# A change to a kernel

A Trainium2 kernel in Tile. Each change is traced through the code before it is run; then its result is given, and at the end why.

## The inputs

From the reference program:

~~~python
D_MODEL = 1024
BATCH = 1
SEQ = 1024
DEPTH = 2
MIX_WIDTH = D_MODEL
CONV_CH = MIX_WIDTH // 2
CONV_WIDTH = 31
SG_CH = MIX_WIDTH - CONV_CH
SG_HEADS = 4
SG_HEAD_DIM = SG_CH // SG_HEADS
SG_CHUNK = 128
IN_AB = 2 * CONV_CH + 2 * SG_CH
DIFF_HEAD_DIM = 64
DIFF_HEADS = D_MODEL // (2 * DIFF_HEAD_DIM)
Q_BLOCK = 128
N_BUCKETS = 32
MAX_DISTANCE = 128
D_FF = 4 * D_MODEL
N_EVEN = (DEPTH + 1) // 2
N_ODD = DEPTH // 2
RMS_EPS = 1e-6
LN_EPS = 1e-5
SUBLN_EPS = 1e-5
kernel_name = "hybrid_conv_gmlp_diffattn_adaln_encoder"
_drawn_inputs = setup_inputs
def setup_inputs(seed: int = 0) -> dict:
    key = jax.random.key(seed)
    ks = iter(jax.random.split(key, 40))
    nrm = lambda shape, s: jax.random.normal(next(ks), shape, jnp.float32) * s
    gain = lambda shape: 1.0 + nrm(shape, 0.02)
    D = D_MODEL
    return {
        "x": nrm((BATCH, SEQ, D), 1.0),
        "c": nrm((BATCH, D), 1.0),
        "mix_norm_g": gain((DEPTH, D)),
        "mix_mod_w": nrm((DEPTH, D, 3 * D), 0.5 * D ** -0.5),
        "mix_mod_b": nrm((DEPTH, 3 * D), 0.02),
        "ab_w_in": nrm((N_EVEN, D, IN_AB), D ** -0.5),
        "conv_w": nrm((N_EVEN, CONV_WIDTH, CONV_CH), CONV_WIDTH ** -0.5),
        "conv_b": nrm((N_EVEN, CONV_CH), 0.02),
        "conv_ln_g": gain((N_EVEN, CONV_CH)),
        "conv_ln_b": nrm((N_EVEN, CONV_CH), 0.02),
        "sg_ln_g": gain((N_EVEN, SG_CH)),
        "sg_ln_b": nrm((N_EVEN, SG_CH), 0.02),
        "sg_w": nrm((N_EVEN, SG_HEADS, SG_CHUNK, SG_CHUNK), SG_CHUNK ** -0.5),
        "sg_b": nrm((N_EVEN, SG_HEADS, SG_CHUNK), 0.02),
        "ab_w_out": nrm((N_EVEN, MIX_WIDTH, D), MIX_WIDTH ** -0.5),
        "attn_w_qkv": nrm((N_ODD, D, 3 * D), D ** -0.5),
        "lam_q1": nrm((N_ODD, DIFF_HEAD_DIM), 0.1),
        "lam_k1": nrm((N_ODD, DIFF_HEAD_DIM), 0.1),
        "lam_q2": nrm((N_ODD, DIFF_HEAD_DIM), 0.1),
        "lam_k2": nrm((N_ODD, DIFF_HEAD_DIM), 0.1),
        "subln_g": gain((N_ODD, 2 * DIFF_HEAD_DIM)),
        "attn_w_out": nrm((N_ODD, D, D), D ** -0.5),
        "rel_bias_table": nrm((N_BUCKETS, DIFF_HEADS), 0.2),
        "mlp_norm_g": gain((DEPTH, D)),
        "mlp_mod_w": nrm((DEPTH, D, 3 * D), 0.5 * D ** -0.5),
        "mlp_mod_b": nrm((DEPTH, 3 * D), 0.02),
        "mlp_w1": nrm((DEPTH, D, D_FF), D ** -0.5),
        "mlp_w2": nrm((DEPTH, D_FF, D), D_FF ** -0.5),
        "final_norm_g": gain((D,)),
    }
def setup_inputs(seed=0):
    import zlib
    import numpy as np
    out = dict(_drawn_inputs(seed))
    spreads = {}
    factors = {'mix_norm_g': 8.0,
     'conv_b': 64.0,
     'conv_ln_g': 64.0,
     'conv_ln_b': 64.0,
     'sg_ln_g': 8.0,
     'sg_ln_b': 8.0,
     'sg_b': 8.0,
     'lam_q1': 3.654,
     'lam_q2': 5.672,
     'lam_k2': 4.53,
     'subln_g': 64.0,
     'rel_bias_table': 28.517,
     'mlp_norm_g': 4.735,
     'final_norm_g': 7.55}
    for name, (base, spread) in spreads.items():
        noise = np.random.default_rng([zlib.crc32(name.encode()), seed]).standard_normal(out[name].shape)
        drawn = base * np.exp(spread * noise) if base else spread * noise
        out[name] = __import__('jax').numpy.asarray(drawn.astype(out[name].dtype))
    for name, factor in factors.items():
        out[name] = (out[name] * factor).astype(out[name].dtype)
    return out
~~~

## The kernel

This version passes the check below. Parts that the changes do not touch are left out, as marked.

~~~python
import math
from contextlib import ExitStack
import numpy as np
import concourse.bass as bass
import concourse.tile as tile
from concourse import mybir
from concourse._compat import with_exitstack
F32 = mybir.dt.float32
F32R = mybir.dt.float32r
AF = mybir.ActivationFunctionType
ALU = mybir.AluOpType
SB = bass.MemoryType.SB
PSUM = bass.MemoryType.PSUM
DRAM = bass.MemoryType.DRAM
P = 128
D = 1024
T = 1024
KT = D // P
C = 512
NC = T // C
H = 8
FF = 4096
NBLK = 8
LAM_INIT = 0.8 - 0.6 * math.exp(-0.3)
RMS_EPS = 1e-6
LN_EPS = 1e-5
TAPS = 31
PAD = TAPS // 2
DVE_TAPS = 21
V_MIXG, V_MLPG, V_FING = 0, 16, 32
V_MODB = 40
V_CW = V_MODB + 96
V_CB = V_CW + 124
V_CLG, V_CLB = V_CB + 4, V_CB + 8
V_SLG, V_SLB = V_CB + 12, V_CB + 16
V_SUB = V_CB + 20
NV = V_SUB + 1
@with_exitstack
def trunk(ctx: ExitStack, tc: tile.TileContext, t_in, out):
    nc = tc.nc
    dve, act, pool, pe, sp = nc.vector, nc.scalar, nc.gpsimd, nc.tensor, nc.sync
    def f32(ap):
        return ap.bitcast(F32)
    def opened(**kw):
        return tc.tile_pool(reuse_waits="tile", **kw)
    const = ctx.enter_context(tc.tile_pool(name="const", bufs=1))
    dram = ctx.enter_context(tc.tile_pool(name="dram", bufs=1, space=DRAM))
    wp = ctx.enter_context(tc.tile_pool(name="wp", bufs=3))
    hp = ctx.enter_context(tc.tile_pool(name="hp", bufs=1))
    tmp = ctx.enter_context(tc.tile_pool(name="tmp", bufs=1))
    small = ctx.enter_context(tc.tile_pool(name="small", bufs=6))
    NOSYNC = mybir.DependencyInfo(mybir.DependencyClass.NoSync, mybir.DependencyReason.DATA)
    vec = const.tile([P, NV], F32, name="vec")
    mod = const.tile([P, 96], F32, name="mod")
    gA = const.tile([P, 32], F32, name="gA")
    ident = const.tile([P, P], F32, name="ident")
    ones_r = const.tile([P, P], F32R, name="ones_r")
    one = tmp.tile([P, P], F32, name="one", tag="sq", bufs=2)
    pool.memset(one, 1.0)
    dve.tensor_copy(out=ones_r, in_=one)
    ones = f32(ones_r)
    eps_r = const.tile([P, 1], F32, name="eps_r")
    eps_l = const.tile([P, 1], F32, name="eps_l")
    pool.memset(eps_r, RMS_EPS)
    pool.memset(eps_l, LN_EPS)
    def load(dst, src):
        sp.dma_start(out=dst, in_=src)
    psb = []
    def bank():
        return psb[-1].tile([P, C], F32, name="ps", tag="mm")
    later = []
    def soon(fn, tiles=2):
        later.append([tiles, fn])
    def tick(n=1):
        for e in later:
            e[0] -= n
        while later and later[0][0] < 0:
            later.pop(0)[1]()
    def prep(src, own=None):
        raw = wp.tile([P, D], F32, name="raw", tag="raw", bufs=3)
        load(raw, src)
        hi = (own or wp).tile([P, D], F32R, name="whi", tag="whi", bufs=1 if own else 3)
        lo = (own or wp).tile([P, D], F32R, name="wlo", tag="wlo", bufs=1 if own else 3)
        act.copy(out=hi, in_=raw)
        pool.tensor_tensor(out=lo, in0=raw, in1=f32(hi), op=ALU.subtract)
        return hi, lo
    class Stream:
        def __init__(self, srcs, ahead=2):
            self.srcs, self.ahead, self.got, self.n = srcs, ahead, {}, 0
        def get(self, i):
            while self.n < min(len(self.srcs), i + 1 + self.ahead):
                self.got[self.n] = prep(self.srcs[self.n])
                self.n += 1
            return self.got[i]
    def mm3(ps, wh, wl, ah, al, first, last):
        pe.matmul(ps, wh, ah, start=first, stop=False)
        pe.matmul(ps, wh, al, start=False, stop=False)
        pe.matmul(ps, wl, ah, start=False, stop=last)
    def kcol(k):
        return slice(k * P, (k + 1) * P)
    condp = ExitStack()
    cond = condp.enter_context(tc.tile_pool(name="cond", bufs=1, side="right"))
    cact = cond.tile([P, D], F32, name="cact")
    load(cact, bass.AP(t_in["c"].tensor, t_in["c"].offset, [[0, P], [1, D]]))
    csig = wp.tile([P, D], F32, name="raw", tag="raw", bufs=3)
    act.activation(out=csig, in_=cact, func=AF.Sigmoid)
    dve.tensor_tensor(out=cact, in0=cact, in1=csig, op=ALU.mult)
    def mod_unit(d, n, on_dve, after=None):
        raw = cond.tile([P, D], F32, name="mraw", tag="mraw", bufs=2)
        load(raw, t_in["modw"][d, n])
        acc = mod[:, d * 24 + n:d * 24 + n + 1]
        if on_dve:
            dve.tensor_tensor_reduce(out=raw, in0=raw, in1=cact, op0=ALU.mult, op1=ALU.add,
                                     scale=1.0, scalar=0.0, accum_out=acc)
        else:
            m = pool.tensor_tensor(out=raw, in0=raw, in1=cact, op=ALU.mult)
            if after is not None:
                tc.add_manual_dep(m.ins, after.ins.name, NOSYNC, reason="in the background")
            act.activation(out=raw, in_=raw, func=AF.Copy, accum_out=acc)
    G_COL = [V_MIXG, V_MLPG, V_MIXG + 8, V_MLPG + 8]
    def mod_fin(d, n0, n1):
        cols = slice(d * 24 + n0, d * 24 + n1)
        vb = slice(V_MODB + d * 24 + n0, V_MODB + d * 24 + n1)
        dve.tensor_tensor(out=mod[:, cols], in0=mod[:, cols], in1=vec[:, vb], op=ALU.add)
        if 8 <= n0 < 16:
            a, b = n0 - 8, n1 - 8
            dve.scalar_tensor_tensor(out=gA[:, d * 8 + a:d * 8 + b], in0=mod[:, cols], scalar=1.0,
                                     in1=vec[:, G_COL[d] + a:G_COL[d] + b], op0=ALU.add, op1=ALU.mult)
    def shift(d, m):
        return mod[:, d * 24 + m:d * 24 + m + 1]
    def gate(d, m):
        return mod[:, d * 24 + 16 + m:d * 24 + 17 + m]
    def gcol(d, m):
        return gA[:, d * 8 + m:d * 8 + m + 1]
    def vcol(v):
        return vec[:, v:v + 1]
    background = []
    def bg(n=1):
        for _ in range(n):
            if background:
                background.pop(0)()
    def queue_mod(d, groups, after=None):
        for n0 in groups:
            for n in range(n0, n0 + 8):
                on_dve = d == 0 or d == 1 and n % 2 == 0
                background.append(lambda d=d, n=n, on_dve=on_dve: mod_unit(d, n, on_dve, after))
            background.append(lambda d=d, n0=n0: mod_fin(d, n0, n0 + 8))
    def pin(after):
        t = act.preload_act_table_set("natural_log_exp_and_others")
        tc.add_manual_dep(t.ins, after.ins.name, NOSYNC, reason="table load")
        return t
    def rstd_of(ps, n, eps_t, width=C, after=None):
        ln = tmp.tile([P, C], F32, name="ln", tag="ln")[:, :width]
        with ExitStack() as st:
            if after is not None:
                st.enter_context(tc.issue_after(pin(after).ins))
            act.activation(out=ln, in_=ps, func=AF.Ln, scale=1.0 / n, bias=eps_t)
        r = tmp.tile([P, C], F32, name="r", tag="r", bufs=2)[:, :width]
        act.activation(out=r, in_=ln, func=AF.Exp, scale=-0.5)
        v = tmp.tile([P, C], F32, name="v", tag="ht", bufs=3)[:, :width]
        dve.tensor_scalar(out=v, in0=ps, scalar1=1.0 / n, scalar2=eps_t, op0=ALU.mult, op1=ALU.add)
        t = ln
        dve.tensor_tensor(out=t, in0=r, in1=r, op=ALU.mult)
        dve.scalar_tensor_tensor(out=t, in0=t, scalar=-0.5, in1=v, op0=ALU.mult, op1=ALU.mult)
        dve.scalar_tensor_tensor(out=r, in0=t, scalar=1.5, in1=r, op0=ALU.add, op1=ALU.mult)
        return r
    class Norm:
        def __init__(self, on_pe=False):
            self.on_pe = on_pe
            self.s, self.n, self.rstd, self.last = {}, {}, {}, {}
        def add(self, c, xt, width=C):
            n = self.n[c] = self.n.get(c, 0) + 1
            sq = tmp.tile([P, C], F32, name="sq", tag="sq", bufs=2)[:, :width]
            act.activation(out=sq, in_=xt, func=AF.Square)
            if self.on_pe:
                if n == 1:
                    self.s[c] = bank()
                self.last[c] = pe.matmul(self.s[c], ones, sq, start=n == 1, stop=n == KT)
            elif n == 1:
                self.s[c] = sq
            elif n == 2:
                ss = tmp.tile([P, C], F32, name="ss", tag="ss", bufs=2)[:, :width]
                dve.tensor_tensor(out=ss, in0=self.s[c], in1=sq, op=ALU.add)
                self.s[c] = ss
            else:
                dve.tensor_tensor(out=self.s[c], in0=self.s[c], in1=sq, op=ALU.add)
        def fin(self, c, width=C, pinned=False):
            if not self.on_pe:
                ps = bank()[:, :width]
                self.last[c] = pe.matmul(ps, ones, self.s[c], start=True, stop=True)
                self.s[c] = ps
            self.rstd[c] = rstd_of(self.s[c], D, eps_r, width, self.last[c] if pinned else None)
        def h(self, c, m, xt, d):
            t = tmp.tile([P, C], F32, name="ht", tag="ht", bufs=3)
            dve.scalar_tensor_tensor(out=t, in0=xt, scalar=gcol(d, m), in1=self.rstd[c], op0=ALU.mult, op1=ALU.mult)
            hh = hp.tile([P, C], F32R, name="hh", tag="h", bufs=32)
            hl = hp.tile([P, C], F32R, name="hl", tag="h", bufs=32)
            if m % 2 and not self.on_pe:
                act.activation(out=t, in_=t, func=AF.Identity, bias=shift(d, m))
                act.copy(out=hh, in_=t)
                pool.tensor_tensor(out=hl, in0=t, in1=f32(hh), op=ALU.subtract)
            else:
                act.activation(out=hh, in_=t, func=AF.Identity, bias=shift(d, m))
                dve.scalar_tensor_tensor(out=hl, in0=t, scalar=shift(d, m), in1=f32(hh), op0=ALU.add, op1=ALU.subtract)
            return hh, hl
    def split(out_h, out_l, src, lo_eng=None):
        act.copy(out=out_h, in_=src)
        (lo_eng or dve).tensor_tensor(out=out_l, in0=src, in1=f32(out_h), op=ALU.subtract)
    def open_x():
        st = ExitStack()
        xp = st.enter_context(opened(name="xp", bufs=1, side="right"))
        return st, [[xp.tile([P, C], F32, name=f"x{m}_{c}") for c in range(NC)] for m in range(KT)]
    xst, x = open_x()
    load(vec, t_in["vec"])
    for c in range(NC):
        for m in range(KT):
            load(x[m][c], t_in["xT"][m][:, c * C:(c + 1) * C])
    def upd(ps, d, m, c, xin=None):
        xo = x[m][c]
        dve.scalar_tensor_tensor(out=xo, in0=ps, scalar=gate(d, m), in1=xo if xin is None else xin,
                                 op0=ALU.mult, op1=ALU.add)
    def gemm(ps, w, acts, ks, c, first=True, last=True):
        wh, wl = w
        for k in ks:
            mm3(ps, wh[:, kcol(k)], wl[:, kcol(k)], acts[k][c][0], acts[k][c][1],
                first and k == ks[0], last and k == ks[-1])
    ks8 = list(range(KT))
    def project(get_w, acts, order, d, dn, pinned=False, part=None):
        nrm = Norm()
        hn = [[None] * NC for _ in range(KT)]
        if part is None:
            first, groups = 3, ([3, 4], [5, 6, 7])
            w = [get_w(m) for m in range(first)]
            for c in range(NC):
                po = [bank() for _ in range(first)]
                for k in order:
                    for m in range(first):
                        gemm(po[m], w[m], acts, [k], c, k == order[0], k == order[-1])
                for m in range(first):
                    upd(po[m], d, m, c)
        else:
            mid, (wh, wl) = part
            first, groups = len(mid), ([4], [5, 6, 7])
            k = order[-1]
            for c in range(NC):
                for m in range(first):
                    ps = bank()
                    mm3(ps, wh[:, kcol(m)], wl[:, kcol(m)], acts[k][c][0], acts[k][c][1], True, True)
                    upd(ps, d, m, c, mid[m][c])
        for m in range(first):
            nrm.add(0, x[m][0])
        for g in groups:
            w = [get_w(m) for m in g]
            for c in range(NC):
                if g[0] == 5 and c == 1:
                    for m in range(5):
                        nrm.add(1, x[m][1])
                for m, wm in zip(g, w):
                    tick()
                    ps = bank()
                    gemm(ps, wm, acts, order, c)
                    upd(ps, d, m, c)
                    if c == 0 or g[0] == 5:
                        nrm.add(c, x[m][c])
                if g[0] == 5:
                    def ready(c=c):
                        nrm.fin(c, pinned=pinned and c == 0)
                        for m in range(KT):
                            hn[m][c] = nrm.h(c, m, x[m][c], dn)
                    soon(ready)
        return hn
    with opened(name="mix", bufs=1) as mp, opened(name="mixps", bufs=8, space=PSUM) as psum:
        psb.append(psum)
        nrm = Norm(on_pe=True)
        for c in range(NC):
            for m in range(KT):
# ... lines 277 to 279 left out
        def stripes(name):
            return Stream([t_in[name][i] for i in range(4)], ahead=1)
        wg = stripes("wg")
        gps = None
        for k in range(KT):
            mod_unit(0, 8 + k, k < 2 or k % 2 == 1)
            mod_unit(0, k, k < 2 or k % 2 == 0)
            if k % 2 == 0:
                wg.get(k // 2)
            mod_fin(0, 8 + k, 9 + k)
            mod_fin(0, k, k + 1)
            for c in range(NC):
                h[k][c] = nrm.h(c, k, x[k][c], 0)
            if gps is None:
                gps = [[bank() for c in range(NC)] for m in range(4)]
            wh, wl = wg.get(k // 2)
            def part(m, c, kk):
                ws = slice((kk % 2) * C + m * P, (kk % 2) * C + (m + 1) * P)
                mm3(gps[m][c], wh[:, ws], wl[:, ws], h[kk][c][0], h[kk][c][1], kk == 0, kk == KT - 1)
            if k < KT - 2:
# ... lines 300 to 309 left out
        sgw = mp.tile([P, 512], F32, name="sgw")
        sgb = mp.tile([P, 4, P], F32, name="sgb")
# ... lines 312 to 315 left out
        tb = small.tile([32, H], F32, name="tb", tag="tb", bufs=1)
        load(tb, t_in["tbl"])
        oh = [mp.tile([32, T], F32, name="oh", tag="pr", bufs=2) for _ in range(2)]
# ... lines 319 to 321 left out
        def glu(i, c, pg, pv):
            if c == 0:
                a = mp.tile([P, T + 2 * PAD], F32, name="ap", tag="ap", bufs=4)
                pool.memset(a[:, 0:PAD], 0.0)
                pool.memset(a[:, PAD + T:], 0.0)
                padded.append(a)
            sg = tmp.tile([P, C], F32, name="sg", tag="ht", bufs=3)
            act.activation(out=sg, in_=pg, func=AF.Sigmoid)
            dve.tensor_tensor(out=padded[i][:, PAD + c * C:PAD + (c + 1) * C], in0=pv, in1=sg, op=ALU.mult)
# ... lines 331 to 333 left out
        tsp = dram.tile([H, 2048], F32, name="tsp")
        tsr = [dram.tile([P, 2048], F32, name=f"tsr{j}") for j in range(2)]
        for j in range(4):
# ... lines 337 to 339 left out
            trow = tmp.tile([H, C], F32, name="trow", tag="sq", bufs=2)
            act.activation(out=trow, in_=ps[0:H, :], func=AF.Copy, scale=-1.0)
            load(tsp[:, js], trow)
        lv = tmp.tile([P, 4, 64], F32, name="lv", tag="ss", bufs=2)
        load(lv.rearrange("p a b -> p (a b)"), bass.AP(t_in["lam"].tensor, t_in["lam"].offset, [[0, P], [1, 256]]))
        ls = small.tile([P, 2], F32, name="ls", tag="ls", bufs=1)
        nlam = const.tile([P, 1], F32, name="nlam")
# ... lines 347 to 351 left out
        subg = const.tile([P, 1], F32, name="subg")
# ... lines 353 to 374 left out
        mv = small.tile([P, 8, 2], F32, name="mv", tag="mv", bufs=1)
        vr = small.tile([P, 8], F32, name="vr", tag="vr", bufs=1)
        for t in range(8):
            g = mrp.tile([P, C], F32, name="vg", tag="vg", bufs=8)
            act.activation(out=g, in_=vps[t], func=AF.Gelu)
            st6 = small.tile([P, 6], F32, name="st6", tag="st6")
# ... lines 381 to 385 left out
        vv = small.tile([P, 8], F32, name="vv", tag="vv", bufs=1)
        vt = small.tile([P, 8], F32, name="vt", tag="vt", bufs=1)
# ... lines 388 to 394 left out
        ps = bank()
        pe.matmul(ps, ones, sgw, start=True, stop=True)
# ... lines 397 to 401 left out
        def gating(g):
            for c in range(NC):
                pm = bank()
                for n in range(4):
                    pe.matmul(pm[:, n * P:(n + 1) * P], vg[c * 4 + n][:, g * P:(g + 1) * P],
                              sgw[:, g * P:(g + 1) * P], start=n == 0, stop=n == 3)
                tt = tmp.tile([P, C], F32, name="tt", tag="ht", bufs=3)
                dve.scalar_tensor_tensor(
                    out=tt.rearrange("p (n q) -> p n q", q=P), in0=pm.rearrange("p (n q) -> p n q", q=P),
                    scalar=vcol(V_SLG + g), in1=sgb[:, g:g + 1, :].broadcast_to([P, 4, P]),
                    op0=ALU.mult, op1=ALU.add)
                dve.tensor_tensor(out=zs[g][c], in0=zs[g][c], in1=tt, op=ALU.mult)
        for g in range(4):
            w = wu.get(g)
            us = []
            for c in range(NC):
                pu = bank()
                gemm(pu, w, h, ks8, c)
                u = mrp.tile([P, C], F32, name="u", tag="u", bufs=8)
# ... lines 421 to 428 left out
        def htile():
            return (hp.tile([P, C], F32R, name="zh", tag="h", bufs=32),
                    hp.tile([P, C], F32R, name="zl", tag="h", bufs=32))
# ... lines 432 to 441 left out
        def project_half(half, c, i):
            w = wu.get(4 + 4 * (1 - half) + i)
            for m in (2 * (i % 4), 2 * (i % 4) + 1):
                tick()
                ps = bank()
                for k in range(4):
                    ws = kcol((m % 2) * 4 + k)
                    mm3(ps, w[0][:, ws], w[1][:, ws], *z[4 * half + k][c], k == 0, k == 3)
                upd(ps, 0, m, c)
                if half == 0:
                    nrm.add(c, x[m][c])
# ... lines 453 to 455 left out
        for i in range(4):
            a = padded[i]
            a0 = mp.tile([P, T], F32, name="a0", tag="cv", bufs=6)
            a1 = mp.tile([P, T], F32, name="a1", tag="cv", bufs=6)
            def cw(w):
                return vcol(V_CW + w * 4 + i)
            act.activation(out=a1, in_=a[:, DVE_TAPS:DVE_TAPS + T], func=AF.Copy, scale=cw(DVE_TAPS))
            for w in range(DVE_TAPS + 1, TAPS):
                pr = mp.tile([P, T], F32, name="pr", tag="pr", bufs=2)
# ... lines 465 to 473 left out
        rs = []
        for c in range(NC):
# ... lines 476 to 480 left out
            for i in range(4):
                y = acc[i][:, cs]
                dve.scalar_tensor_tensor(out=y, in0=pmean, scalar=-1.0 / 512, in1=y, op0=ALU.mult, op1=ALU.add)
                sq = tmp.tile([P, C], F32, name="sq", tag="sq", bufs=2)
# ... lines 485 to 487 left out
        for c in range(NC):
            cs = slice(c * C, (c + 1) * C)
            for i in range(4):
                y = acc[i][:, cs]
                dve.tensor_tensor(out=y, in0=y, in1=rs[c], op=ALU.mult)
                sg = tmp.tile([P, C], F32, name="sg", tag="ht", bufs=3)
# ... lines 494 to 506 left out
            def ready(c=c):
                nrm.fin(c, pinned=c == 0)
                for m in range(KT):
                    h[m][c] = nrm.h(c, m, x[m][c], 1)
            soon(ready)
        bg(100)
    def mlp(l, d, nxt):
        with opened(name="mlp", bufs=1) as mp, opened(name="mlpps", bufs=8, space=PSUM) as psum:
# ... lines 515 to 522 left out
            for b in range(NBLK):
                f = [[None] * NC for _ in range(4)]
                def up(i, c):
# ... lines 526 to 530 left out
                    r = tmp.tile([P, C], F32, name="rl", tag="ht", bufs=3)
                    act.activation(out=r, in_=ps, func=AF.Relu)
                    fh = mp.tile([P, C], F32R, name="fh", tag="f", bufs=22)
                    fl = mp.tile([P, C], F32R, name="fl", tag="f", bufs=22)
# ... lines 535 to 538 left out
                if b == 0:
                    for g in ((0, 1, 2), (3,)):
                        for c in range(NC):
                            for i in g:
                                up(i, c)
                else:
                    for i in range(4):
                        for c in range(NC):
                            up(i, c)
                    bg(2)
                def down(m, c, w, half=None):
                    wh, wl = w
                    hs = slice(0, C) if half is None else slice(half * 256, half * 256 + 256)
                    tick()
                    ps = bank()[:, hs]
                    for k in range(4):
                        s = kcol((m % 2) * 4 + k)
                        mm3(ps, wh[:, s], wl[:, s], f[k][c][0][:, hs], f[k][c][1][:, hs], k == 0, k == 3)
                    dve.scalar_tensor_tensor(out=x[m][c][:, hs], in0=ps, scalar=gate(d, m), in1=x[m][c][:, hs],
                                             op0=ALU.mult, op1=ALU.add)
                if b < NBLK - 1:
                    for m in range(KT):
# ... lines 561 to 563 left out
                        bg(1)
                else:
                    w = [ws.get(8 * b + 4 + i) for i in range(3)]
                    w.append(prep(t_in["w2"][l, b, 3], mp))
                    for n, sub in enumerate(nxt.parts):
                        for m in range(KT):
                            down(m, sub[0], w[m // 2], sub[1])
                            nrm.add(sub[0] if sub[1] is None else sub, xs(m, sub), C if sub[1] is None else C // 2)
                        soon(lambda sub=sub: nxt(nrm, sub))
                    if l == 1:
                        tick(9)
    queue_mod(2, [8, 0, 16])
    queue_mod(3, [8, 0, 16])
    xsp = dram.tile([KT, NC, P, C], F32, name="xsp")
    def xs(m, sub):
        t = x[m][sub[0]]
        return t if sub[1] is None else t[:, sub[1] * 256:sub[1] * 256 + 256]
    def to_attn(nrm, sub):
        c = sub[0]
        nrm.fin(c)
        if c == 0:
            bg(100)
        for m in range(KT):
            h[m][c] = nrm.h(c, m, x[m][c], 2)
            load(xsp[m, c], x[m][c])
    to_attn.parts = ((0, None), (1, None))
    mlp(0, 1, to_attn)
    osp = dram.tile([H, 2, P, T], F32, name="osp")
    ast = ctx.enter_context(ExitStack())
    ap = ast.enter_context(opened(name="at", bufs=1))
    atps = ctx.enter_context(ExitStack())
    psum = atps.enter_context(opened(name="atps", bufs=2, space=PSUM))
    psb.append(psum)
    if True:
        ws = Stream([t_in["wqkv"][m] for hd in range(H) for m in (8 + hd, hd, 16 + hd)], ahead=1)
        SC = -(64 ** -0.5)
        def qkv(hd):
            K = [ap.tile([P, T], F32R, name=f"K{j}", tag="K", bufs=4) for j in range(2)]
            Vh = ap.tile([P, KT, P], F32R, name="Vh", tag="V", bufs=4)
            Vl = ap.tile([P, KT, P], F32R, name="Vl", tag="V", bufs=4)
            Q = [None] * NC
            res = (K, Q, Vh, Vl)
            yield res
            for c in range(NC):
                cs = slice(c * C, (c + 1) * C)
                for which in range(3):
                    hot = ExitStack()
                    wh, wl = ws.get(3 * hd + which)
                    tick()
                    ps = bank()
                    for k in range(KT):
                        mm3(ps, wh[:, kcol(k)], wl[:, kcol(k)], h[k][c][0], h[k][c][1], k == 0, k == KT - 1)
                    hot.enter_context(tc.high_priority(offset=300))
                    if which == 0:
                        act.copy(out=K[0][0:64, cs], in_=ps[0:64])
                        act.copy(out=K[1][64:128, cs], in_=ps[64:128])
                        dve.tensor_tensor(out=K[0][64:128, cs], in0=ps[0:64], in1=f32(K[0][0:64, cs]), op=ALU.subtract)
                        dve.tensor_tensor(out=K[1][0:64, cs], in0=ps[64:128], in1=f32(K[1][64:128, cs]), op=ALU.subtract)
                    elif which == 1:
                        qs = [ap.tile([P, C], F32R, name="Q", tag="Q", bufs=10) for _ in range(4)]
                        Q[c] = qs
                        act.activation(out=qs[0][0:64], in_=ps[0:64], func=AF.Copy, scale=SC)
                        act.activation(out=qs[2][64:128], in_=ps[64:128], func=AF.Copy, scale=SC)
                        dve.scalar_tensor_tensor(out=qs[1][0:64], in0=ps[0:64], scalar=SC, in1=f32(qs[0][0:64]),
                                                 op0=ALU.mult, op1=ALU.subtract)
                        dve.scalar_tensor_tensor(out=qs[3][64:128], in0=ps[64:128], scalar=SC, in1=f32(qs[2][64:128]),
                                                 op0=ALU.mult, op1=ALU.subtract)
                        for q in (0, 1):
                            load(f32(qs[q][64:128]), f32(qs[q][0:64]))
                            load(f32(qs[2 + q][0:64]), f32(qs[2 + q][64:128]))
                    else:
                        vT = tmp.tile([P, C], F32, name="vT", tag="ss", bufs=2)
                        act.copy(out=vT, in_=ps)
                        pt = bank()
                        for n in range(4):
                            pe.transpose(pt[:, n * P:(n + 1) * P], vT[:, n * P:(n + 1) * P], ident)
                        vs = slice(c * 4, c * 4 + 4)
                        split(Vh[:, vs, :].rearrange("p a b -> p (a b)"), Vl[:, vs, :].rearrange("p a b -> p (a b)"), pt)
                    hot.close()
                    yield None
        def attend(hd, K, Q, Vh, Vl, fill):
            B = apr.tile([P, 1920], F32, name="B", tag="B", bufs=2)
            src, rep = tsp[hd:hd + 1, :], tsr[hd % 2]
            load(rep, bass.AP(src.tensor, src.offset, [[0, P], [1, 2048]]))
            load(B, bass.AP(rep.tensor, rep.offset + 127, [[2047, P], [1, 1920]]))
            for c in range(NC):
                osb = tmp.tile([P, C], F32, name="osb", tag="ss", bufs=2)
                for pr in range(2):
                    ATh = apr.tile([P, KT, 256], F32R, name="ATh", tag="ATh", bufs=1)
                    ATl = apr.tile([P, KT, 256], F32R, name="ATl", tag="ATl", bufs=1)
                    for u in range(2):
                        qb = c * 4 + pr * 2 + u
                        qs = slice((pr * 2 + u) * P, (pr * 2 + u + 1) * P)
                        win = B[:, 896 - P * qb:896 - P * qb + T]
                        E, s = [], small.tile([P, 2], F32, name="s", tag="s")
                        for j in range(2):
                            S = psum.tile([P, T], F32, name="S", tag="S", bufs=2)
                            for n in range(NC):
                                sl = slice(n * C, (n + 1) * C)
                                pe.matmul(S[:, sl], Q[c][2 * j][:, qs], K[j][:, sl], start=True, stop=False)
                                pe.matmul(S[:, sl], Q[c][2 * j + 1][:, qs], K[j][:, sl], start=False, stop=True)
                            L = apr.tile([P, T], F32, name="L", tag="E", bufs=4)
                            mn = small.tile([P, 1], F32, name="mn", tag="mn")
                            dve.tensor_tensor_reduce(out=L, in0=S, in1=win, op0=ALU.add, op1=ALU.min, scale=1.0,
                                                     scalar=3e38, accum_out=mn)
                            act.activation(out=L, in_=L, func=AF.Exp, bias=mn, scale=-1.0, accum_out=s[:, j:j + 1])
                            E.append(L)
                        r = small.tile([P, 2], F32, name="rs", tag="rs")
                        dve.reciprocal(out=r, in_=s)
                        dve.tensor_tensor(out=r[:, 1:2], in0=r[:, 1:2], in1=nlam, op=ALU.mult)
                        act.activation(out=E[0], in_=E[0], func=AF.Copy, scale=r[:, 0:1])
                        dve.scalar_tensor_tensor(out=E[0], in0=E[1], scalar=r[:, 1:2], in1=E[0], op0=ALU.mult, op1=ALU.add)
                        pt = psum.tile([P, KT, P], F32, name="pt", tag="T", bufs=1)
                        for k in range(KT):
                            pe.transpose(pt[:, k, :], E[0][:, kcol(k)], ident)
                        us = slice(u * P, (u + 1) * P)
                        act.copy(out=ATh[:, :, us], in_=pt)
                        dve.tensor_tensor(out=ATl[:, :, us], in0=pt, in1=f32(ATh[:, :, us]), op=ALU.subtract)
                        fill()
                    po = bank()
                    for k in range(KT):
                        pe.matmul(po[:, 0:256], Vh[:, k, :], ATh[:, k, :], start=k == 0, stop=False)
                        pe.matmul(po[:, 0:256], Vh[:, k, :], ATl[:, k, :], start=False, stop=False)
                        pe.matmul(po[:, 0:256], Vl[:, k, :], ATh[:, k, :], start=False, stop=k == KT - 1)
                    act.copy(out=osb[:, pr * 256:(pr + 1) * 256], in_=po[:, 0:256])
                sq = tmp.tile([P, C], F32, name="sq", tag="sq", bufs=2)
                act.activation(out=sq, in_=osb, func=AF.Square)
                sh = tmp.tile([P, C], F32R, name="sh", tag="ht", bufs=3)
                sl = tmp.tile([P, C], F32R, name="sl", tag="ht", bufs=3)
                split(sh, sl, sq, pool)
                ps = bank()
                pe.matmul(ps, ones_r, sh, start=True, stop=False)
                pe.matmul(ps, ones_r, sl, start=False, stop=True)
                r = rstd_of(ps, P, eps_l)
                dve.scalar_tensor_tensor(out=osb, in0=osb, scalar=subg, in1=r, op0=ALU.mult, op1=ALU.mult)
                if hd == H - 1:
                    o[hd][c] = (hp.tile([P, C], F32R, name="oh", tag="h", bufs=32),
                                hp.tile([P, C], F32R, name="ol", tag="h", bufs=32))
                    split(*o[hd][c], osb)
                else:
                    oh = tmp.tile([P, C], F32R, name="oh", tag="ht", bufs=3)
                    ol = tmp.tile([P, C], F32R, name="ol", tag="ht", bufs=3)
                    split(oh, ol, osb, pool)
                    load(osp[hd, 0][:, c * C:(c + 1) * C], f32(oh))
                    load(osp[hd, 1][:, c * C:(c + 1) * C], f32(ol))
        o = [[None] * NC for _ in range(H)]
        mid = []
        def early():
            for hd in range(H - 1):
                for c in range(NC):
                    th = hp.tile([P, C], F32R, name="th", tag="h", bufs=32)
                    tl = hp.tile([P, C], F32R, name="tl", tag="h", bufs=32)
                    load(f32(th), osp[hd, 0][:, c * C:(c + 1) * C])
                    load(f32(tl), osp[hd, 1][:, c * C:(c + 1) * C])
                    o[hd][c] = (th, tl)
            for m in range(4):
                t = ap.tile([P, T], F32, name="xm", tag="K" if m < 2 else "V", bufs=4)
                for c in range(NC):
                    load(t[:, c * C:(c + 1) * C], xsp[m, c])
                mid.append([t[:, 0:C], t[:, C:T]])
            for m in range(4):
                w = wo.get(m)
                for c in range(NC):
                    ps = bank()
                    gemm(ps, w, o, ks8[:-1], c)
                    dve.scalar_tensor_tensor(out=mid[m][c], in0=ps, scalar=gate(2, m), in1=mid[m][c],
                                             op0=ALU.mult, op1=ALU.add)
                    yield None
        wo = Stream([t_in["wo1"][m] for m in range(KT)], ahead=0)
        gen = qkv(0)
        cur = next(gen)
        for _ in gen:
            pass
        tick(9)
        xst.close()
        condp.close()
        atr = ctx.enter_context(ExitStack())
        apr = atr.enter_context(opened(name="atr", bufs=1, side="right"))
        for hd in range(H):
            gen = qkv(hd + 1) if hd + 1 < H else early()
            nxt = next(gen) if hd + 1 < H else None
            attend(hd, *cur, lambda: next(gen, None))
            for _ in gen:
                pass
            cur = nxt
    atr.close()
    atps.close()
    xst, x = open_x()
    for c in range(NC):
        for m in range(4, KT):
            load(x[m][c], xsp[m, c])
    with opened(name="wops", bufs=8, space=PSUM) as psum:
        psb.append(psum)
        raw = wp.tile([P, 4, P], F32, name="raw", tag="raw", bufs=3)
        for m in range(4):
            load(raw[:, m, :], t_in["wo1"][m][:, kcol(KT - 1)])
        w7h = wp.tile([P, 4 * P], F32R, name="whi", tag="whi", bufs=3)
        w7l = wp.tile([P, 4 * P], F32R, name="wlo", tag="wlo", bufs=3)
        split(w7h, w7l, raw.rearrange("p a b -> p (a b)"), pool)
        h = project(wo.get, o, ks8, 2, 3, part=(mid, (w7h, w7l)))
    ast.close()
    def to_out(nrm, sub):
        c, half = sub
        key, w = (c, C) if half is None else (sub, 256)
        nrm.fin(key, w)
        t0 = c * C + (half or 0) * 256
        for m in range(KT):
            o = xs(m, sub)
            dve.scalar_tensor_tensor(out=o, in0=o, scalar=vcol(V_FING + m), in1=nrm.rstd[key],
                                     op0=ALU.mult, op1=ALU.mult)
            load(out[m][:, t0:t0 + w], o)
    to_out.parts = ((0, None), (1, 0), (1, 1))
    mlp(1, 3, to_out)
    xst.close()
def _units(w):
    k, m = w.shape
    return w.reshape(k // 1024, 8, P, m // P, P).transpose(3, 0, 2, 1, 4).reshape(m // P, k // 1024, P, 1024)
def _cols(v):
    return v.reshape(-1, P).T
def _stripes(w):
    return w.reshape(4, 2, P, 512).transpose(0, 2, 1, 3).reshape(4, P, 1024)
def _onehot():
    r = np.arange(-(T - 1), T)
    n = np.abs(r)
    big = 7 + sum((n >= t).astype(int) for t in (8, 12, 16, 23, 32, 46, 64, 91))
    b = np.where(r > 0, 16, 0) + np.where(n < 8, n, np.minimum(big, 15))
    o = np.zeros((32, 2048), np.float32)
    o[b, np.arange(2 * T - 1)] = 1.0
    return o
def _layout(i):
# ... lines 794 to 804 left out
    return {
# ... lines 806 to 821 left out
        "onehot": _onehot(),
        "ident": np.eye(P, dtype=np.float32),
    }
def kernel(**inputs):
    import concourse.bacc as _bacc
    from concourse.bass_utils import run_bass_kernel_spmd as _run
    nc = _bacc.Bacc("TRN2", target_bir_lowering=False, num_devices=1, dynamic_dma_scratch_size=1024)
    arrays, t_in = {}, {}
    for name, v in _layout(inputs).items():
        v = np.ascontiguousarray(v)
        arrays["in_" + name] = v
        t_in[name] = nc.dram_tensor("in_" + name, v.shape, mybir.dt.from_np(v.dtype), kind="ExternalInput").ap()
    out = nc.dram_tensor("out_T", (KT, P, T), F32, kind="ExternalOutput").ap()
    with tile.TileContext(nc, schedule_with_timeline_sim=True) as tc:
        trunk(tc, t_in, out)
    r = _run(nc, [arrays], core_ids=[0])
# ... lines 838 to 840 left out
~~~

## The check

Each version is built for the chip and then run in the instruction-level simulator with its race detector on. The run must end, and the outputs must be finite and agree with the reference within bounds. A version can fail by a data race, a semaphore race, a deadlock, NaN or inf, wrong values, a read of memory that it has not written, or a refusal by the build. The simulator fills memory that was never written with NaN and refuses most reads of bytes that still belong to an earlier tile. Tile gives a tile its slot at its first write; tiles of one tag take their slots in the order in which the code first writes them, while other ready work may be reordered; a deadlock over slots is found when the kernel is built.

## Change 1, to the kernel above

~~~diff
--- before.py
+++ after.py
@@ -142,7 +142,7 @@
     def queue_mod(d, groups, after=None):
         for n0 in groups:
             for n in range(n0, n0 + 8):
-                on_dve = d == 0 or d == 1 and n % 2 == 0
+                on_dve = d != 1 or n % 2 == 0
                 background.append(lambda d=d, n=n, on_dve=on_dve: mod_unit(d, n, on_dve, after))
             background.append(lambda d=d, n0=n0: mod_fin(d, n0, n0 + 8))
     def pin(after):
@@ -195,7 +195,7 @@
             dve.scalar_tensor_tensor(out=t, in0=xt, scalar=gcol(d, m), in1=self.rstd[c], op0=ALU.mult, op1=ALU.mult)
             hh = hp.tile([P, C], F32R, name="hh", tag="h", bufs=32)
             hl = hp.tile([P, C], F32R, name="hl", tag="h", bufs=32)
-            if m % 2 and not self.on_pe:
+            if m % 2 and d > 1:
                 act.activation(out=t, in_=t, func=AF.Identity, bias=shift(d, m))
                 act.copy(out=hh, in_=t)
                 pool.tensor_tensor(out=hl, in0=t, in1=f32(hh), op=ALU.subtract)
@@ -641,59 +641,63 @@
                         split(Vh[:, vs, :].rearrange("p a b -> p (a b)"), Vl[:, vs, :].rearrange("p a b -> p (a b)"), pt)
                     hot.close()
                     yield None
-        def attend(hd, K, Q, Vh, Vl, fill):
-            B = apr.tile([P, 1920], F32, name="B", tag="B", bufs=2)
-            src, rep = tsp[hd:hd + 1, :], tsr[hd % 2]
-            load(rep, bass.AP(src.tensor, src.offset, [[0, P], [1, 2048]]))
-            load(B, bass.AP(rep.tensor, rep.offset + 127, [[2047, P], [1, 1920]]))
-            for c in range(NC):
-                osb = tmp.tile([P, C], F32, name="osb", tag="ss", bufs=2)
-                for pr in range(2):
-                    ATh = apr.tile([P, KT, 256], F32R, name="ATh", tag="ATh", bufs=1)
-                    ATl = apr.tile([P, KT, 256], F32R, name="ATl", tag="ATl", bufs=1)
-                    for u in range(2):
-                        qb = c * 4 + pr * 2 + u
-                        qs = slice((pr * 2 + u) * P, (pr * 2 + u + 1) * P)
-                        win = B[:, 896 - P * qb:896 - P * qb + T]
-                        E, s = [], small.tile([P, 2], F32, name="s", tag="s")
-                        for j in range(2):
-                            S = psum.tile([P, T], F32, name="S", tag="S", bufs=2)
-                            for n in range(NC):
-                                sl = slice(n * C, (n + 1) * C)
-                                pe.matmul(S[:, sl], Q[c][2 * j][:, qs], K[j][:, sl], start=True, stop=False)
-                                pe.matmul(S[:, sl], Q[c][2 * j + 1][:, qs], K[j][:, sl], start=False, stop=True)
-                            L = apr.tile([P, T], F32, name="L", tag="E", bufs=4)
-                            mn = small.tile([P, 1], F32, name="mn", tag="mn")
-                            dve.tensor_tensor_reduce(out=L, in0=S, in1=win, op0=ALU.add, op1=ALU.min, scale=1.0,
-                                                     scalar=3e38, accum_out=mn)
-                            act.activation(out=L, in_=L, func=AF.Exp, bias=mn, scale=-1.0, accum_out=s[:, j:j + 1])
-                            E.append(L)
-                        r = small.tile([P, 2], F32, name="rs", tag="rs")
-                        dve.reciprocal(out=r, in_=s)
-                        dve.tensor_tensor(out=r[:, 1:2], in0=r[:, 1:2], in1=nlam, op=ALU.mult)
-                        act.activation(out=E[0], in_=E[0], func=AF.Copy, scale=r[:, 0:1])
-                        dve.scalar_tensor_tensor(out=E[0], in0=E[1], scalar=r[:, 1:2], in1=E[0], op0=ALU.mult, op1=ALU.add)
-                        pt = psum.tile([P, KT, P], F32, name="pt", tag="T", bufs=1)
-                        for k in range(KT):
-                            pe.transpose(pt[:, k, :], E[0][:, kcol(k)], ident)
-                        us = slice(u * P, (u + 1) * P)
-                        act.copy(out=ATh[:, :, us], in_=pt)
-                        dve.tensor_tensor(out=ATl[:, :, us], in0=pt, in1=f32(ATh[:, :, us]), op=ALU.subtract)
-                        fill()
-                    po = bank()
-                    for k in range(KT):
-                        pe.matmul(po[:, 0:256], Vh[:, k, :], ATh[:, k, :], start=k == 0, stop=False)
-                        pe.matmul(po[:, 0:256], Vh[:, k, :], ATl[:, k, :], start=False, stop=False)
-                        pe.matmul(po[:, 0:256], Vl[:, k, :], ATh[:, k, :], start=False, stop=k == KT - 1)
-                    act.copy(out=osb[:, pr * 256:(pr + 1) * 256], in_=po[:, 0:256])
+        class Head:
+            def __init__(self, hd, K, Q, Vh, Vl):
+                self.hd, self.K, self.Q, self.V = hd, K, Q, (Vh, Vl)
+                self.B = apr.tile([P, 1920], F32, name="B", tag="B", bufs=2)
+                src, rep = tsp[hd:hd + 1, :], tsr[hd % 2]
+                load(rep, bass.AP(src.tensor, src.offset, [[0, P], [1, 2048]]))
+                load(self.B, bass.AP(rep.tensor, rep.offset + 127, [[2047, P], [1, 1920]]))
+            def softmax(self, qb):
+                c, qs = qb // 4, slice((qb % 4) * P, (qb % 4 + 1) * P)
+                win = self.B[:, 896 - P * qb:896 - P * qb + T]
+                E, s = [], small.tile([P, 2], F32, name="s", tag="s")
+                for j in range(2):
+                    S = psum.tile([P, T], F32, name="S", tag="S", bufs=2)
+                    for n in range(NC):
+                        sl = slice(n * C, (n + 1) * C)
+                        pe.matmul(S[:, sl], self.Q[c][2 * j][:, qs], self.K[j][:, sl], start=True, stop=False)
+                        pe.matmul(S[:, sl], self.Q[c][2 * j + 1][:, qs], self.K[j][:, sl], start=False, stop=True)
+                    L = apr.tile([P, T], F32, name="L", tag="E", bufs=4)
+                    mn = small.tile([P, 1], F32, name="mn", tag="mn")
+                    dve.tensor_tensor_reduce(out=L, in0=S, in1=win, op0=ALU.add, op1=ALU.min, scale=1.0,
+                                             scalar=3e38, accum_out=mn)
+                    act.activation(out=L, in_=L, func=AF.Exp, bias=mn, scale=-1.0, accum_out=s[:, j:j + 1])
+                    E.append(L)
+                r = small.tile([P, 2], F32, name="rs", tag="rs")
+                dve.reciprocal(out=r, in_=s)
+                dve.tensor_tensor(out=r[:, 1:2], in0=r[:, 1:2], in1=nlam, op=ALU.mult)
+                act.activation(out=E[0], in_=E[0], func=AF.Copy, scale=r[:, 0:1])
+                dve.scalar_tensor_tensor(out=E[0], in0=E[1], scalar=r[:, 1:2], in1=E[0], op0=ALU.mult, op1=ALU.add)
+                self.E = E[0]
+            def turn(self, qb, E):
+                if qb % 2 == 0:
+                    self.A = [apr.tile([P, KT, 256], F32R, name="AT", tag=f"AT{i}", bufs=1) for i in range(2)]
+                pt = psum.tile([P, KT, P], F32, name="pt", tag="T", bufs=1)
+                for k in range(KT):
+                    pe.transpose(pt[:, k, :], E[:, kcol(k)], ident)
+                us = slice((qb % 2) * P, (qb % 2 + 1) * P)
+                split(self.A[0][:, :, us], self.A[1][:, :, us], pt)
+            def values(self, qb):
+                c, pr = qb // 4, (qb % 4) // 2
+                if pr == 0:
+                    self.osb = tmp.tile([P, C], F32, name="osb", tag="ss", bufs=2)
+                (Vh, Vl), (Ah, Al) = self.V, self.A
+                po = bank()
+                for k in range(KT):
+                    pe.matmul(po[:, 0:256], Vh[:, k, :], Ah[:, k, :], start=k == 0, stop=False)
+                    pe.matmul(po[:, 0:256], Vh[:, k, :], Al[:, k, :], start=False, stop=False)
+                    pe.matmul(po[:, 0:256], Vl[:, k, :], Ah[:, k, :], start=False, stop=k == KT - 1)
+                osb = self.osb
+                act.copy(out=osb[:, pr * 256:(pr + 1) * 256], in_=po[:, 0:256])
+                if pr == 1:
+                    soon(lambda: self.norm(c, osb), 1)
+            def norm(self, c, osb):
+                hd = self.hd
                 sq = tmp.tile([P, C], F32, name="sq", tag="sq", bufs=2)
                 act.activation(out=sq, in_=osb, func=AF.Square)
-                sh = tmp.tile([P, C], F32R, name="sh", tag="ht", bufs=3)
-                sl = tmp.tile([P, C], F32R, name="sl", tag="ht", bufs=3)
-                split(sh, sl, sq, pool)
                 ps = bank()
-                pe.matmul(ps, ones_r, sh, start=True, stop=False)
-                pe.matmul(ps, ones_r, sl, start=False, stop=True)
+                pe.matmul(ps, ones, sq, start=True, stop=True)
                 r = rstd_of(ps, P, eps_l)
                 dve.scalar_tensor_tensor(out=osb, in0=osb, scalar=subg, in1=r, op0=ALU.mult, op1=ALU.mult)
                 if hd == H - 1:
@@ -739,13 +743,34 @@
         condp.close()
         atr = ctx.enter_context(ExitStack())
         apr = atr.enter_context(opened(name="atr", bufs=1, side="right"))
+        head = Head(0, *cur)
+        head.softmax(0)
         for hd in range(H):
             gen = qkv(hd + 1) if hd + 1 < H else early()
             nxt = next(gen) if hd + 1 < H else None
-            attend(hd, *cur, lambda: next(gen, None))
-            for _ in gen:
-                pass
-            cur = nxt
+            prev = None
+            for qb in range(8):
+                E = head.E
+                if qb < 7:
+                    head.softmax(qb + 1)
+                    next(gen, None)
+                else:
+                    for _ in gen:
+                        pass
+                    if hd + 1 < H:
+                        new = Head(hd + 1, *nxt)
+                        new.softmax(0)
+                if prev is not None:
+                    tick()
+                    head.values(prev)
+                    prev = None
+                head.turn(qb, E)
+                if qb % 2:
+                    prev = qb
+            tick()
+            head.values(prev)
+            head = new
+        tick(9)
     atr.close()
     atps.close()
     xst, x = open_x()
~~~

### Trace

1. Hunks in order.
 - `queue_mod`: `on_dve` becomes true for every n of d=2 and d=3; touches the `mraw` tiles and `mod` columns.
 - `Norm.h`: the ACT/pool path now needs `d > 1`, so d=1 takes the DVE path; tags `ht` and `h`.
 - `attend` becomes class `Head` with `softmax`, `turn`, `values`, `norm`. Tags: `B`, `S`, `E`, `T`, `AT0`/`AT1` (formerly `ATh`/`ATl`), `mm`, `ss`, `sq`, `ht`. `norm` uses one fp32 matmul in place of two on split operands, and is deferred through `soon(..., 1)`.
 - Driver loop: softmax runs one block ahead, `values` runs late, and `tick()` calls are added, with `tick(9)` at the end.

2. `on_dve`. For d=2, odd n, the branch becomes `dve.tensor_tensor_reduce(out=raw, in0=raw, in1=cact, ..., accum_out=acc)`, already used for even n of d=1. Operands are SBUF, `[P, D]`, with a `[P,1]` accumulator in `mod`. `mod_fin` reads the same columns afterwards. The value is the same sum; this closes.

3. `Norm.h`. Both branches give hh as the rounded value of t+shift and hl as the remainder. d=0 was excluded by `on_pe` and is now excluded by `d > 1`. d=1 moves to `dve.scalar_tensor_tensor(out=hl, in0=t, scalar=shift(d, m), ...)` with t left unshifted, so the shift is added once. Correct.

4. E slots, `bufs=4`. `softmax(0)` takes two; at qb=0 `softmax(1)` takes two, then `turn(0)` reads E[0] of block 0. At qb=1 `softmax(2)` needs two slots; block 0's are free once `softmax(0)` and `turn(0)`, both traced earlier, have read them. At qb=7 `new.softmax(0)` needs two slots; block 6's are free once `softmax(6)` and `turn(6)`, both traced earlier, have read them. `E = head.E` is taken before `softmax` overwrites the attribute, so `turn` receives the right block.

5. AT slots, `bufs=1`. `turn(0)` and `turn(1)` fill one pair; at qb=2 `head.values(prev)` with prev=1 precedes `turn(2)`, which creates the next pair. Block 7's `values` runs after the loop, before the next head's `turn(0)`. `split(self.A[0][:, :, us], ..., pt)` has the shapes `[P, 8, 128]` of the removed copy and subtract.

6. Could the Q slots (10) deadlock? The next head's c0 Q at qb=1 needs four while eight are held: two are free, and two wait for the current head's `softmax(3)`, traced at qb=2. That softmax needs two E slots; block 1's are freed by `softmax(1)` and `turn(1)`, and `turn(1)` uses tag `T` and no `mm` bank. The c1 Q at qb=4 similarly waits for `softmax(7)` at qb=6, which needs two E slots; block 5's are freed by `softmax(5)` and `turn(5)`. `turn(5)` writes the AT pair opened by `turn(4)`, which needs `values(3)`, which needs one `mm` bank; the stalled Q projection holds only the other. No cycle appears.

7. PSUM space: S is 2x2 banks, pt is 2, mm is 2, totalling 8 as before. The `norm` matmul has `ones` and `sq` both fp32, the pairing `Norm.fin` already uses. `start=True` clears the written-bits of its bank and overwrites its output, so stale written-bits do not matter, consistent with the Trainium skill's PSUM page on the first matmul of a group.

8. `ss` slots (2) are shared by `osb` and `vT`. When does each deferred norm fire? `tick` subtracts one and fires below 0, so a count of 1 needs two ticks. In a head with hd<7, `qkv` yields its result once and then six times, each of the six preceded by a tick, at qb=0..5. The call at qb=6 ends the generator without a tick.
 - `values(3)` is traced at qb=4 and queues c=0. The qb=5 call ticks it to 0; the explicit `tick()` at qb=6 fires it, before `values(5)` opens the next `osb`.
 - `values(7)` after the loop queues c=1 with count 1, after that place's `tick()`. In the next head, qb=0 ticks it to 0 and qb=1 fires it, before `vT` at qb=2.
 At most two `ss` tiles are live, so no slot deadlock for these heads.

9. What changes at hd=7? There `gen = early()`, and `nxt` is None, so no `next` is made before the block loop. At qb=0 the driver runs `head.softmax(1)` then `next(gen, None)`, which enters `early` from its top. Its first loop is `for hd in range(H - 1): for c in range(NC)` with `load(f32(th), osp[hd, 0][:, c * C:(c + 1) * C])` and the matching `tl` load from `osp[hd, 1]`. So are `osp[0..6]` all written by then?

10. Their only writer is `norm`: `load(osp[hd, 0][:, c * C:(c + 1) * C], f32(oh))` and its `ol` twin. For hd=0..5 both halves fired by qb=1 of the following head. For hd=6, c=0 fired at hd=6, qb=6. For hd=6, c=1, `values(7)` ran after the hd=6 loop and appended `[1, fn]` to `later`. Between that and hd=7, qb=0 lie only `head = new`, the creation of `early()`, and `softmax(1)`, none of which ticks.

11. Does `early` itself tick before those loads? No: the loads are its first statements, and its later `gemm` and `wo.get` do not tick either. The first tick in head 7 is at qb=2 (1 to 0), and the second at qb=4 (0 to -1) fires `norm` for head 6, c=1. Its stores to `osp[6, 0][:, 512:1024]` and `osp[6, 1][:, 512:1024]` are therefore traced four blocks after the loads of the same ranges.

12. Could dependency tracking repair this? It orders accesses as traced: the load comes first and the store becomes a write-after-read successor. `osp` is one DRAM tile with `bufs=1`, and each range `[hd, j][:, c]` has no other writer, so 2 x 128 x 512 fp32 values are never-written memory at the load. The removed `attend` wrote osp inline before `early` began; the deferral breaks that.

13. Consequence: `o[6][1]` holds the simulator's NaN fill. `early`'s `gemm(ps, w, o, ks8[:-1], c)` includes k=6 and c=1, so `mid[m][1]` would carry it to the output.

14. Remaining places. B has two slots for heads hd and hd+1, and `tsr[hd % 2]` alternates with them. In head 7, `osb` of (6,1) and (7,0) coexist in two slots; `norm(6,1)` fires at qb=4, before `values(5)` opens (7,1). `tick(9)` flushes the last norm inside the open pools. At hd=7 `head = new` leaves the same object, unused afterwards.

15. Forecast: the build should go through, with no race or slot cycle found in the printed lines. The certain fault, on every schedule, is the read of half of `osp[6]` before its only store. Its class is a read of unwritten memory; NaN downstream is the secondary symptom.

Verdict before the run: it reads memory that it has not written, or goes out of bounds (chance of passing: 3 in 100).

### Result

The version produced NaN or inf.

~~~text
NonfiniteError: osp_7200 has 65536 nan elements, 100%
~~~

## Trying a fix

Steps 9 to 12 found this fault. The message's osp_7200 is the tile `osp`, and its 65536 elements at 100% are P x C, 128 x 512, one load's range. `early` must trace head 6's pending `norm` before its loads; other heads need no change.

~~~diff
--- before.py
+++ after.py
@@ -714,4 +714,5 @@
         mid = []
         def early():
+            tick(9)
             for hd in range(H - 1):
                 for c in range(NC):
~~~

The only entry in `later` when `early` starts is head 6's second norm, so `tick(9)` traces both `osp[6]` stores before the loads, which then wait for them. Head 7 opens its first `osb` later, so two `ss` slots suffice, and the 28 loaded tiles plus four of `o[7]` still fill exactly 32 `h` slots. The norm takes one `mm` bank before the first `gemm`, with no cycle in sight. A later fault hidden by the NaN remains the main risk. Chance of passing: 90 in 100.

The patched version passed the check.

The run confirms, in the simulator and not on a chip, that both stores of the last half of `osp[6]` now precede `early`'s loads, and the slots fit. The patch cures the fault. It gives up a little of the deferral: that `norm` is traced at qb=0 of head 7, where earlier heads' fire at qb=1. A `tick(9)` in the driver for the last head, before its block loop, would trace the stores before the loads too; it was not run.

## Why change 1 failed

The deciding rule is Tile's, and the code sets the order: Tile takes dependencies in traced order, so a load traced before the only store of its bytes waits for no store. Before the change, `attend` ran the stores inline and head 6's call returned before `early` began, so `early` found every half stored. A chip (not run) would be harmed: it would load whatever bytes `osp` held.

The trace in hindsight. The cause is the one the trace reached. Steps 9 to 11 decided it, and their tick counts recount correctly. Step 12's 2 x 128 x 512 covers both parts; the message counts one. Step 15 misplaced the report: "NaN downstream is the secondary symptom". The check reported NaN in `osp` itself, the first thing met. The class that step 15 and the verdict named, a read of unwritten memory, is therefore not the one that the check gave, though the unwritten bytes are the cause. Step 13's path into `mid` was not reached by the failing run. The patched version keeps every other change shown, so the doubts on Q, E, `ss` and PSUM slots in steps 4 to 8 are settled for the simulator.

To carry over. When stores are moved into a countdown queue such as `soon`, count the ticks up to the first traced load of those bytes, especially in the last trip, where a different generator takes over and no longer ticks.
